# A change to a kernel

A Trainium2 kernel in raw Bass. Each change is traced through the code before it is run; then its result is given, and at the end why.

## The inputs

From the reference program:

~~~python
D_MODEL = 2048
BATCH = 1
SEQ = 256
DEPTH = 2
PLE_DIM = 256
N_BRANCH = 3
BRANCH_W = D_MODEL // 2
W_A = BRANCH_W
S5_GROUP = 16
S5_GROUPS = W_A // S5_GROUP
S5_STATE = 64
S5_DT_MIN = 0.001
S5_DT_MAX = 0.1
W_B = BRANCH_W
HY_ORDER = 2
HY_EMB = 33
HY_FF = 64
HY_DECAY_TARGET = 0.01
HY_FAST_DECAY = 0.3
HY_SLOW_DECAY = 1.5
MLA_HEADS = BRANCH_W // 128
MLA_NOPE = 128
MLA_ROPE = 64
MLA_V = 128
MLA_Q_LORA = D_MODEL // 4
MLA_KV_LORA = D_MODEL // 4
W_C = MLA_HEADS * MLA_V
ROPE_BASE = 10000.0
Q_BLOCK = 128
LN_EPS = 1e-5
RMS_EPS = 1e-6
DEEPNORM_ALPHA = (2 * DEPTH) ** 0.25
DEEPNORM_BETA = (8 * DEPTH) ** -0.25
SPLIT_SIZES = (W_A, W_A, 3 * W_B, W_B, MLA_Q_LORA, MLA_KV_LORA, MLA_ROPE, W_C,
               N_BRANCH * D_MODEL, D_MODEL)
N_IN = sum(SPLIT_SIZES)
kernel_name = "hybrid_s5_hyena_mla_deepnorm_encoder"
~~~

The reference program's inputs, by name, type and shape:

~~~text
x: float32 [1, 256, 2048]
p: float32 [2, 1, 256, 256]
positions: int32 [1, 256]
w_in: float32 [2, 2048, 16448]
s5_lambda_re: float32 [2, 2, 64, 64]
s5_lambda_im: float32 [2, 2, 64, 64]
s5_log_dt: float32 [2, 2, 64]
s5_b_re: float32 [2, 2, 64, 64, 16]
s5_b_im: float32 [2, 2, 64, 64, 16]
s5_c_re: float32 [2, 2, 64, 16, 64]
s5_c_im: float32 [2, 2, 64, 16, 64]
s5_d: float32 [2, 1024]
s5_w_glu: float32 [2, 1024, 1024]
s5_b_glu: float32 [2, 1024]
hy_conv_w: float32 [2, 3, 3072]
hy_conv_b: float32 [2, 3072]
hy_w1: float32 [2, 33, 64]
hy_b1: float32 [2, 64]
hy_w2: float32 [2, 64, 64]
hy_b2: float32 [2, 64]
hy_freq: float32 [2, 2, 64]
hy_w3: float32 [2, 64, 4096]
hy_b3: float32 [2, 4096]
hy_bias: float32 [2, 2, 1024]
mla_q_norm: float32 [2, 512]
mla_w_uq: float32 [2, 512, 1536]
mla_kv_norm: float32 [2, 512]
mla_w_ukv: float32 [2, 512, 2048]
w_lift: float32 [2, 3, 1024, 2048]
w_out: float32 [2, 2048, 2048]
w_ple: float32 [2, 256, 2048]
ln_g: float32 [2, 2048]
ln_b: float32 [2, 2048]
~~~

## The kernel

This version passes the check below. Parts that the changes do not touch are left out, as marked.

~~~python
import math
from contextlib import ExitStack
import numpy as np
import concourse.bass as bass
from concourse import mybir
F32 = mybir.dt.float32
F32R = mybir.dt.float32r
I32 = mybir.dt.int32
ALU = mybir.AluOpType
ACT = mybir.ActivationFunctionType
AX = mybir.AxisListType.X
P = 128
T = 256
# ... lines 14 to 17 left out
WT = W // P
HEADS = 8
# ... lines 20 to 22 left out
PAIRS = 4
COLS = WT * DIRS * PAIRS
CHUNKS = 4
CW = 512
STEP = 4
# ... lines 28 to 37 left out
SCALE = 192 ** -0.5
# ... lines 39 to 47 left out
HALF_PI = math.pi / 2
# ... lines 49 to 53 left out
B_K = B_Q + 3
B_V = B_K + 2
# ... lines 56 to 66 left out
STAGES = ["ax", "s5", "glu", "mla", "lifta", "hyc", "lift", "ple", "out"]
FILLS = {
    "ax":   [4, 4, 0, 0, 0, 0, 0, 0],
    "s5":   [32, 32, 8, 8, 16, 8, 8, 8],
    "glu":  [1, 1, 1, 1, 0, 0, 0, 0],
    "mla":  [11, 11, 1, 1, 9, 9, 9, 9],
    "lifta": [4, 4, 4, 4, 0, 0, 0, 0],
    "hyc":  [4, 4, 6, 4, 18, 18, 18, 18],
    "lift": [4, 4, 4, 4, 0, 0, 0, 0],
    "ple":  [5, 5, 8, 8, 2, 2, 2, 2],
    "out":  [2, 2, 2, 2, 2, 2, 2, 2],
# ... lines 78 to 84 stand in the diff
def nth(layer, stage, bank, n):
    before = sum(FILLS[s][bank] for s in STAGES[:STAGES.index(stage)])
    return layer * PER_LAYER[bank] + (before + 1) + n
def read_out(layer, stage, bank, n):
    return nth(layer, stage, bank, n) + 1
# ... lines 90 to 102 left out
    def __init__(self, eng, sem, layer, per_layer, first=0):
        self.eng, self.sem, self.base, self.n, self.per = eng, sem, layer * per_layer + first, 0, per_layer
    def did(self, ins):
        ins.then_inc(self.sem, 1)
        self.n += 1
    def wait(self, back=0):
        self.eng.wait_ge(self.sem, self.base + (self.n - back))
# ... lines 110 to 119 left out
def trunk(nc, x, blocks, lp, ln, bc, w1, w2, b3, decay, feats, pT, pos, angles, consts, out):
    with ExitStack() as ctx:
        def sb(name, cols, parts=P, dt=F32):
            return ctx.enter_context(nc.sbuf_tensor(name, [parts, cols], dt))
        def sem(name):
            return ctx.enter_context(nc.semaphore(name))
        XX = sb("XX", 2 * DT * T, dt=F32R)
        XH, XL = XX[:, 0:DT * T], XX[:, DT * T:2 * DT * T]
        ring = sb("ring", RING * HALF)
        WH, WL = sb("WH", BLK, dt=F32R), sb("WL", BLK, dt=F32R)
# ... lines 130 to 136 stand in the diff
        sb("pad", 32)
        arena_at = nc.sbuf_base
        assert arena_at % 128 == 0, arena_at
        ARENA = nc.alloc_sbuf_tensor_at("ARENA", [P, 130 * T + T // 2], F32, offset=arena_at)
        def area(at, n):
            return ARENA[:, at * T:(at + n) * T]
# ... lines 143 to 160 left out
        PROJ = area(1, 64)
        PROJt = split(PROJ, 64)
        U = area(65, 8)
        Ut = split(U, WT)
        BC_AT = 49 * T
        U4 = area(73, 8)
# ... lines 167 to 169 left out
        E, EZ, ET, F, M = area(90, 4), area(94, 2), area(98, 4), area(102, 5), area(112, 1)
# ... lines 171 to 178 left out
        LRAW, GRAW = area(65, 3)[:, 0:640], area(68, 3)[:, 0:640]
        PA, PB = area(71, 1), area(72, 1)
        YAH, YAL, SIG = parts("YAH", 73, 8), parts("YAL", 81, 8), area(89, 8)
# ... lines 182 to 190 stand in the diff
        QN, QR, QT, KN = area(105, 8), area(113, 4), area(117, 4), area(121, 8)
        YC = area(51, 8)
        BC = area(0, 24)
# ... lines 194 to 196 left out
        ZT, YRE, TM = HH, ED, area(69, 4)
# ... lines 198 to 213 left out
        def tiles(buf, at, n, w=T):
            return buf[:, at:at + n * w].rearrange("p (n w) -> p n w", w=w)
# ... lines 216 to 223 left out
        psum_free = [sem(f"psum_free{b}") for b in range(8)]
# ... lines 225 to 240 left out
        f_ready, m_ready, s_ready = sem("f_ready"), sem("m_ready"), sem("s_ready")
        ys_written, y4_free, y_loaded = sem("ys_written"), sem("y4_free"), sem("y_loaded")
# ... lines 243 to 248 stand in the diff
        z_in, yf_ready, yb_ready = sem("z_in"), sem("yf_ready"), sem("yb_ready")
        direct_ready = sem("direct_ready")
# ... lines 251 to 258 left out
        def load_number(layer, block_, turn=0, per=0):
# ... lines 260 to 262 left out
        def split_number(layer, block_, turn=0, per=0):
# ... lines 264 to 271 left out
        def lift_a(k):
            return B_LIFTA + k
# ... lines 274 to 293 left out
        def make_wl_quarter(q, layer, *which):
            nc.vector.wait_ge(wh_ready[q], split_number(layer, *which))
            nc.vector.tensor_tensor(wl[q], raw(which[0], q), wh[q].bitcast(F32),
                                    ALU.subtract).then_inc(w_used[slot(which[0], q // 2)], 1)
        def make_wl(eng, vec, layer, *which, halves=(0, 1)):
            for half in halves:
                for q in (2 * half, 2 * half + 1):
                    eng.wait_ge(wh_ready[q], split_number(layer, *which))
                    vec.tensor_tensor(wl[q], raw(which[0], q), wh[q].bitcast(F32),
                                      ALU.subtract).then_inc(w_used[slot(which[0], half)], 1)
        @block.sync
        def _(sp):
# ... lines 306 to 316 left out
            for i in range(GROUPS):
                for b in (2 * i, 2 * i + 1):
                    sp.wait_ge(psum_free[b], read_out(DEPTH - 1, "out", b, 1))
# ... lines 320 to 322 left out
        def _(pool):
            g = nc.gpsimd
            pool.dma_start(U[:, 0:T].bitcast(I32), pos).then_inc(pos_loaded, 16)
            pool.dma_start(ANG[:], angles).then_inc(pos_loaded, 16)
# ... lines 327 to 330 left out
            for layer in range(DEPTH):
# ... lines 332 to 335 left out
                def load_input(m):
# ... lines 337 to 339 left out
                    for s_ in range(2):
                        for t in range(STEP):
                            rows = slice(64 * s_ + 16 * t, 64 * s_ + 16 * t + 16)
                            pool.dma_start(split(U4[rows, m * T:(m + 1) * T], 4), by_step[s_, t]).then_inc(u4_loaded, 16)
                for m in range(WT):
                    pool.wait_ge(psum_free[m % 2], read_out(layer, "ax", m % 2, m // 2))
# ... lines 346 to 349 left out
                def spread_lags(ct):
                    pool.wait_ge(psum_free[4], read_out(layer, "s5", 4, ct * 2 + 1))
# ... lines 352 to 354 left out
                    for s_ in range(2):
                        for t in range(STEP):
                            rows = slice(64 * s_ + 16 * t, 64 * s_ + 16 * t + 16)
                            pool.dma_start(split(M[rows, :], 4), by_half[s_][:, :, (STEP - 1 - t) * 16:(2 * STEP - 1 - t) * 16]).then_inc(m_ready, 16)
                def turn_outputs(ct):
                    for b in (6, 7):
                        pool.wait_ge(psum_free[b], read_out(layer, "s5", b, ct))
# ... lines 362 to 364 left out
                    by_group = y_scratch[ct].rearrange("(s t h) (q g c) -> q s g h t c", s=2, t=STEP, q=2, g=2)
                    for q in range(PAIRS):
                        for g_ in range(2):
                            rows = slice(32 * q + 16 * g_, 32 * q + 16 * g_ + 16)
                            pool.dma_start(split(U4[rows, ct * T:(ct + 1) * T], STEP), by_group[q // 2, q % 2, g_]).then_inc(y_loaded, 16)
                for ct in range(WT):
                    if ct:
                        turn_outputs(ct - 1)
                    spread_lags(ct)
                turn_outputs(WT - 1)
                pool.wait_ge(yl_ready, layer * 4 + 1)
                pool.dma_start(W1[0:33, :], w1[layer]).then_inc(late_loaded, 16)
                pool.dma_start(W2[0:64, :], w2[layer]).then_inc(late_loaded, 16)
                pool.dma_start(FE[0:33, :], feats).then_inc(late_loaded, 16)
                for c in range(CHUNKS):
                    if c:
                        pool.wait_ge(psum_free[7], read_out(layer, "hyc", 7, hyc((c - 1) // 2, "taps", (c - 1) % 2, 7)))
# ... lines 382 to 386 left out
                    if c == 0:
                        pool.wait_ge(psum_full[5], nth(layer, "mla", 5, 8))
                    elif c == 2:
                        pool.wait_ge(psum_free[7], read_out(layer, "hyc", 7, hyc(0, "inv", 1, 7)))
# ... lines 391 to 397 left out
        def round_phase(dve, st, src, k, r, last=None):
# ... lines 399 to 410 left out
        def _(dve):
# ... lines 412 to 445 left out
            pre.did(v.tensor_copy(U[:, T:2 * T], U[:, 0:T].bitcast(I32))); pre.wait()
            pre.did(v.tensor_scalar(U[:, 2 * T:3 * T], U[:, T:2 * T], ANG[:, 0:1], None, ALU.mult)); pre.wait()
# ... lines 448 to 452 left out
            for i in range(GROUPS):
                dve.wait_ge(xh_ready, i + 1)
                v.tensor_tensor(group(XL, i), group(RES, i), group(XH, i).bitcast(F32), ALU.subtract).then_inc(xl_ready, 1)
# ... lines 456 to 460 left out
            for layer in range(DEPTH):
                st = Steps(dve, dve_step, layer, DVE_STEPS)
                full = lambda b, s, n: dve.wait_ge(psum_full[b], nth(layer, s, b, n))
                out_of = lambda b, s, n: dve.wait_ge(psum_free[b], read_out(layer, s, b, n))
                free = lambda ins, b: ins.then_inc(psum_free[b], 1)
# ... lines 466 to 504 left out
                st.did(v.tensor_tensor(S[6], S[6], S[7], ALU.subtract)); st.wait()
# ... lines 506 to 517 left out
                st.did(v.tensor_tensor(lr[2], PA[:, 0:COLS], PB[:, 0:COLS], ALU.subtract)); st.wait()
# ... lines 519 to 522 left out
                def product(a, b, o, n, minus, plus):
# ... lines 524 to 527 left out
                    st.did(v.tensor_tensor(o_r, pa, pb, ALU.subtract)); st.wait()
# ... lines 529 to 560 left out
                for ct in range(WT):
                    def add_block(j):
                        tile_ = PROJ[:, bass.ds(ct * (8 * T) + j * T, T)]
                        dve.wait_ge(moved, layer * (9 * WT) + (ct * WT + (j + WT + 1)))
                        free(v.tensor_tensor(tile_, tile_, bank[j % 2][:, 0:T], ALU.add), j % 2)
# ... lines 566 to 584 left out
                    dve.wait_ge(psum_free[4], nth(layer, "s5", 4, ct * 2))
                    v.tensor_tensor(DIAG, con("eye16"), PAR[:, bass.ds(ct + LP["d"][0], 1)].to_broadcast([P, 16]), ALU.mult).then_inc(diag_ready, 1)
                    st.wait(2)
                    v.tensor_tensor(half(E, 0), half(T1, 0), half(T1, 1), ALU.subtract).then_inc(e_ready, 1)
# ... lines 589 to 599 left out
                    add_block(0)
                    st.wait()
                    v.tensor_tensor(half(CS, 1), half(T2, 1), half(T2, 0), ALU.subtract).then_inc(frac_ready, 1)
                    st.did(v.tensor_tensor(terms(T1, 5), cr, g_r, ALU.mult))
                    dve.wait_ge(frac_ready, layer * WT + (ct + 1))
# ... lines 605 to 610 stand in the diff
                            full(b, "s5", ct - 1)
                        else:
                            dve.wait_ge(psum_free[b], nth(layer, "s5", b, ct))
                    st.wait()
                    st.did(v.tensor_tensor(F[:, 0:40 * 16], ft[0], ft[1], ALU.subtract))
                    wl_for(2, 0)
                    st.wait()
# ... lines 618 to 624 stand in the diff
                    v.scalar_tensor_tensor(out=F[:, 40 * 16:80 * 16], in0=ft[0], scalar=-1.0, in1=ft[1],
                                           op0=ALU.mult, op1=ALU.subtract).then_inc(f_ready, 1)
                    wl_for(3, 0)
                    wl_for(3, 1)
                    wl_for(3, 2)
                    add_block(2)
# ... lines 631 to 677 left out
                    v.tensor_tensor(state(0), by_seg(half(V, 0)), by_seg(half(T2, 1)), ALU.subtract).then_inc(s_ready, 1)
                    wl_for(6, 2)
                    v.tensor_tensor(state(1), by_seg(half(T2, 0)), by_seg(half(V, 1)), ALU.add).then_inc(s_ready, 1)
                    wl_for(6, 3)
                    dve.wait_ge(s_ready, layer * (2 * WT) + (ct * 2 + 2))
# ... lines 683 to 690 left out
                for i in range(2):
# ... lines 692 to 697 left out
                    for j in range(LORA_T):
                        c = PROJt[:, 24 + i * LORA_T + j, :]
# ... lines 700 to 705 left out
                    v.tensor_tensor(split(CL[:, i * LORA_T * T:(i + 1) * LORA_T * T], 2), split(c, 2), high.bitcast(F32), ALU.subtract).then_inc(latent_ready, 1)
                dve.wait_ge(z_ready, layer * 3 + 1)
                for m in range(WT):
                    out_of(m // 2, "glu", 0)
                    st.did(v.tensor_tensor(SIG[:, m * T:(m + 1) * T], SIG[:, m * T:(m + 1) * T], PROJt[:, 34 + m, :], ALU.mult)); st.wait()
                for q in range(4):
                    make_wl_quarter(q, layer, after_q(q))
                full(3, "glu", 0)
# ... lines 714 to 732 stand in the diff
                out_of(1, "mla", 5)
# ... lines 734 to 748 stand in the diff
                    free(v.tensor_scalar(ARG[0], bank[i][:, 0:T], par(f"b{i + 1}"), par(f"freq{i}"), ALU.add, ALU.mult), i)
                    out_of(i, "mla", 10)
                    round_phase(dve, st, *ARG, arg_ready)
                dve.wait_ge(arg_ready, layer * 2 + 2)
                v.memset(B3, 0.0).then_inc(b3_cleared, 1)
                bct = tiles(BC, 0, 24)
                hh = HH.rearrange("p (q c) -> p q c", q=4)
                frt, fit, yret, yimt = (b.rearrange("p (m c) -> p m c", m=2) for b in (FRE, FIM, YRE, YIM))
                def short_conv(m):
                    u, o = PROJt[:, m, :], bct[:, m, :]
# ... lines 759 to 765 left out
                for h in range(HEADS):
# ... lines 767 to 820 left out
                def even_odd(o, c):
# ... lines 822 to 827 left out
                    v.tensor_tensor(ED[:, 2 * CW:4 * CW], b, f, ALU.subtract).then_inc(ed_ready, 1)
# ... lines 829 to 846 left out
                def product(o, m, half):
# ... lines 848 to 853 left out
                    t1, t3 = TM[:, 0:CW], TM[:, CW:2 * CW]
# ... lines 855 to 891 left out
                def yb_low(half):
                    part = slice(half * 4 * T, (half + 1) * 4 * T)
                    dve.wait_ge(yh_ready, layer * 4 + (3 + half))
                    v.tensor_tensor(YBL[:, part], BC[:, part], YBH[:, part].bitcast(F32), ALU.subtract).then_inc(yl_ready, 1)
# ... lines 896 to 903 left out
                for k in range(24):
# ... lines 905 to 908 left out
                    if s_ == 1 and o == 0:
                        dve.wait_ge(yh_ready, layer * 4 + 2)
                        v.tensor_tensor(YCL, YC, YCH.bitcast(F32), ALU.subtract).then_inc(yl_ready, 1)
# ... lines 912 to 997 left out
                def low_part(i):
                    dve.wait_ge(xh_ready, layer * GROUPS + (GROUPS + i + 1))
                    v.tensor_tensor(group(XL, i), group(RES, i), group(XH, i).bitcast(F32), ALU.subtract).then_inc(xl_ready, 1)
# ... lines 1001 to 1038 left out
                else:
                    channels(1)
                    make_wl_quarter(0, layer, NEXT)
                    low_part(0)
                    make_wl_quarter(1, layer, NEXT)
                    low_part(1)
                    channels(3)
                    make_wl_quarter(2, layer, NEXT)
                    low_part(2)
                    make_wl_quarter(3, layer, NEXT)
# ... lines 1049 to 1051 left out
        def _(act):
            a = nc.scalar
            for half in range(2):
# ... lines 1055 to 1061 stand in the diff
                a.activation(group(XH, i), group(RES, i), ACT.Copy).then_inc(xh_ready, 1)
            for layer in range(DEPTH):
                st = Steps(act, act_step, layer, ACT_STEPS)
                full = lambda b, s, n: act.wait_ge(psum_full[b], nth(layer, s, b, n))
                out_of = lambda b, s, n: act.wait_ge(psum_free[b], read_out(layer, s, b, n))
                free = lambda ins, b: ins.then_inc(psum_free[b], 1)
# ... lines 1068 to 1071 left out
                a.activation(S[9], S[5], ACT.Tanh, scale=0.5).then_inc(tanh_ready, 1)
                a.activation(S[10], S[6], ACT.Sin, scale=0.5).then_inc(tanh_ready, 1)
                a.activation(S[11], S[8], ACT.Sin, bias=half_pi, scale=-0.5).then_inc(tanh_ready, 1)
                for m in range(WT):
# ... lines 1076 to 1078 left out
                    full(m % 2, "ax", m // 2)
                    by_step = UP[m].rearrange("p (t c) -> p t c", t=STEP)
                    a.activation(by_step, bank[m % 2][:, T:2 * T].rearrange("p (c t) -> p t c", t=STEP), ACT.Copy).then_inc(moved, 1)
                    if m == 1:
                        act.wait_ge(consts_loaded, 16)
                        a.activation(EZ, CON[:, 0:2 * T], ACT.Copy, scale=0.0).then_inc(zeroed, 1)
                act.wait_ge(tanh_ready, layer * 3 + 3)
                def outputs_out(ct):
                    act.wait_ge(y4_free, layer * WT + (ct + 1))
                    for g in range(2):
# ... lines 1089 to 1094 stand in the diff
                        a.activation(PROJ[:, bass.ds(ct * (8 * T) + j * T, T)], bank[j % 2][:, T:2 * T], ACT.Copy).then_inc(moved, 1)
                    def turned(g):
                        full(4 + g, "s5", ct * (2, 1)[g])
                        free(a.activation(ET[:, g * CW:(g + 1) * CW], bank[4 + g][:, :], ACT.Copy), 4 + g)
                    def first_step(g, d):
                        rows, k = slice(64 * g, 64 * g + 64), (STEP - 1) * (1 - d)
                        into = EZ[rows, :].rearrange("p (r d q g h) -> p r d q g h", r=2, d=2, q=PAIRS, g=2)[:, :, d, :, g, :]
                        of = E[rows, :].rearrange("p (r d q k h) -> p r d q k h", r=2, d=2, q=PAIRS, k=STEP)[:, :, d, :, k, :]
                        return a.activation(into, of, ACT.Copy)
# ... lines 1104 to 1115 left out
                    a.activation(UC, U4[:, ct * T:(ct + 1) * T], ACT.Copy).then_inc(uc_ready, 1)
# ... lines 1117 to 1128 left out
                    a.activation(sin_, sin_, ACT.Sin, scale=-2 * PI_LOW)
                    st.wait()
                    make_wh(act, 1, layer, B_S5 + 3, ct, 8)
                    a.activation(cos_, cos_, ACT.Sin, bias=half_pi, scale=-2 * PI_LOW)
# ... lines 1133 to 1141 left out
                    split_high(4)
                    evict(4)
                    split_high(5)
# ... lines 1145 to 1150 stand in the diff
                        if ct == 4:
                            for b in (0, 1):
# ... lines 1153 to 1164 stand in the diff
                def silu(i):
                    z = PROJ[:, (34 + i * WT) * T:(42 + i * WT) * T]
                    a.activation(z, z, ACT.Silu).then_inc(z_ready, 1)
# ... lines 1168 to 1174 left out
                for m in range(12):
                    full(m % 2, "mla", m // 2)
                    dst = tiles(QN, 0, 8)[:, m, :] if m < 8 else tiles(QR, 0, 4)[:, m - 8, :]
                    free(a.activation(dst, bank[m % 2][:, 0:T], ACT.Copy), m % 2)
                    make_wh_quarter(act, m % 4, layer, after_q(m))
                act.wait_ge(glu_done, layer * 8 + 8)
                a.activation(YAH, U, ACT.Copy).then_inc(yh_ready, 1)
# ... lines 1182 to 1185 left out
                for t in range(2):
# ... lines 1187 to 1193 left out
                    a.activation(H2 if t else H1, ARG[2], ACT.Sin).then_inc(hid_ready, 1)
                for h in range(HEADS):
                    for i in range(2):
# ... lines 1197 to 1200 left out
                        free(a.activation(PR[:, i * T:(i + 1) * T], bank[4 + i][:, 0:T], ACT.Exp, bias=SM[:, i * 4 + 1:i * 4 + 2],
                                          scale=SCALE, accum_out=SM[:, i * 4 + 2:i * 4 + 3]), 4 + i)
                    for b in range(2):
# ... lines 1204 to 1207 left out
                        if h == 1:
                            act.wait_ge(qk_ready, layer * 2 + 2)
                        for t in range(2):
                            full(t, "lifta", h // 2)
                            act.wait_ge(psum_free[2 + t], nth(layer, "lifta", 2 + t, h // 2))
# ... lines 1213 to 1221 left out
                for k in range(24):
# ... lines 1223 to 1243 left out
                    if k % 6 == 3:
                        g = k // 6
                        for t in range(2):
# ... lines 1247 to 1249 left out
                            else:
                                act.wait_ge(psum_free[2 + t], nth(layer, "hyc", 2 + t, g))
                            free(a.activation(GA[:, t, :], bank[t][:, :], ACT.Sigmoid), t)
                    if s_ == 9:
                        full(7, "hyc", hyc(o, "fwd", 1, 7))
                        act.wait_ge(z_in, layer * ZIN + (26 if o else 24))
                        for m in range(8):
                            a.activation(HH[:, m * T:(m + 1) * T], BC[:, m * T:(m + 1) * T], ACT.Copy, scale=par("hy_bias", o * 8 + m)).then_inc(direct_ready, 1)
# ... lines 1258 to 1326 left out
        def _(pe):
            mm = nc.tensor.matmul
            for b in range(8):
                pe.sem_inc(psum_free[b], 1)
            for q in range(4):
                pe.sem_inc(parts_used[q], 1)
            for layer in range(DEPTH):
                def take_bank(b, stage, n):
                    pe.wait_ge(psum_free[b], nth(layer, stage, b, n))
                def out_of(b, stage, n):
                    pe.wait_ge(psum_free[b], read_out(layer, stage, b, n))
                def done(ins, b):
                    ins.then_inc(psum_full[b], 1)
                pending = []
                def release(ins):
                    if pending:
                        ins.then_inc(*pending.pop(0))
                def settle():
                    while pending:
                        pe.drain().then_inc(*pending.pop(0))
# ... lines 1347 to 1407 left out
                def wide_half(b, half, *which, ahead=None):
                    for i in range(8):
# ... lines 1410 to 1418 left out
                        ins = mm(bank[b][:, :], h, xx[:, :, k, :], start=(k == 0), stop=(k == DT - 1), skip_group_check=True)
                        release(ins)
                        ins = mm(bank[b][:, 0:T], l, xh[:, k, :], start=False, stop=(k == DT - 1), skip_group_check=True)
                        if i == 3:
                            ins.then_inc(parts_used[q], 1)
                        elif i < 7:
                            release(ins)
                    pending.append((parts_used[q], 1))
                    return ins
                def wide_block(b, *which, ahead=None):
                    wide_half(b, 0, *which)
                    done(wide_half(b, 1, *which, ahead=ahead), b)
# ... lines 1431 to 1437 stand in the diff
                    uc = lambda q, g: UC[:, (q // 2 * 2 + g) * HOPS:(q // 2 * 2 + g + 1) * HOPS]
                    halves = [slice(64 * g, 64 * g + 64) for g in range(2)]
# ... lines 1440 to 1446 left out
                    def turn():
                        for i in range(8):
                            for g in range(2):
                                ins = nc.tensor.transpose(bank[4 + g][:, i * 64:(i + 1) * 64], E[halves[g], i * P:(i + 1) * P], ident[halves[g], halves[g]])
                                if i == 7:
                                    done(ins, 4 + g)
                                else:
                                    release(ins)
# ... lines 1455 to 1501 left out
                    def states_made(ct):
                        pe.wait_ge(s_ready, layer * (2 * WT) + (ct * 2 + 2))
                    def outputs(ct):
                        pe.wait_ge(direct_done, layer * (2 * WT) + (ct * 2 + 2))
                        for q in range(2):
                            for d in range(2):
                                for r in range(2):
                                    for s_ in range(2):
                                        for g in range(2):
                                            f = part_of(F, r, d, 2 * q + s_, 80)[halves[g], (1 - d) * 16:(1 - d) * 16 + 64]
                                            x_ = part_of(SP, r, d, 2 * q + s_, SEG)[halves[g], 2 * d:2 * d + HOPS]
                                            ins = mm(bank[7 - g][halves[s_], q * HOPS:(q + 1) * HOPS], f, x_, start=False, stop=(d == 1 and r == 1), skip_group_check=True)
                                            if q == d == r == s_ == 1:
                                                done(ins, 7 - g)
                                            else:
                                                release(ins)
                    def all_made():
                        matrices_made()
# ... lines 1520 to 1528 stand in the diff
                        direct()
                    turn()
# ... lines 1531 to 1541 left out
                for i in range(2):
                    pe.wait_ge(sq_ready, layer * 8 + (4 * i + 4))
                    take_bank(4 + i, "mla", 0)
                    for j in range(LORA_T):
                        ins = mm(bank[4 + i][:, 0:T], ones, SQ[i * LORA_T + j], start=(j == 0), stop=(j == LORA_T - 1))
# ... lines 1547 to 1552 left out
                for k in range(WT):
                    w = unsplit(B_GLU + k // 2)
                    pe.wait_ge(gelu_ready, layer * WT + (k + 1))
# ... lines 1556 to 1590 left out
                for half in range(2):
# ... lines 1592 to 1594 left out
                    for k in range(LORA_T):
                        part_made(k, B_V + half)
                        for t in range(2):
                            hi, lo = ch[:, 1, k // 2, k % 2, token[t]], cl[:, LORA_T + k, token[t]]
                            for n, (x_, w_) in enumerate(((hi, wh), (lo, wh), (hi, wl))):
                                ins = mm(bank[b + t][:, :], x_, w_[k], start=(k == n == 0), stop=(k == LORA_T - 1 and n == 2))
                                if n < 2:
                                    release(ins)
                            if k == LORA_T - 1:
                                done(ins, b + t)
                            elif t:
                                ins.then_inc(parts_used[k], 1)
                            else:
                                release(ins)
                    pending.append((parts_used[LORA_T - 1], 1))
                pe.wait_ge(hid_ready, layer * 2 + 1)
                take_bank(1, "mla", 10)
                done(mm(bank[1][:, 0:T], W2[0:64, :], H1[0:64, :], start=True, stop=True), 1)
                pe.wait_ge(qk_ready, layer * 2 + 2)
                for b in (0, 1):
# ... lines 1615 to 1628 stand in the diff
                    for i in range(2):
                        pe.wait_ge(prob_ready, layer * 16 + (h * 2 + i + 1))
                        for kt_ in range(2):
                            ins = nc.tensor.transpose(bank[6][:, kt_ * T + i * P:kt_ * T + (i + 1) * P],
                                                      PR[:, i * T + kt_ * P:i * T + (kt_ + 1) * P], ident)
                    done(ins, 6)
# ... lines 1635 to 1637 left out
                    if h == 0:
                        for b in (2, 3, 7):
                            out_of(b, "mla", 0)
                    out_of(6, "mla", 1 + h)
                    take_bank(7, "mla", 1 + h)
                    for k in range(2):
                        ins = mm(bank[7][:, 0:T], VV[:, k * W + h * P:k * W + (h + 1) * P],
                                 PT[:, (h % 2) * 2 * T + k * T:(h % 2) * 2 * T + (k + 1) * T], start=(k == 0), stop=(k == 1))
# ... lines 1646 to 1799 left out
                for g in range(GROUPS):
                    for b in (2 * g, 2 * g + 1):
                        take_bank(b, "out", 1)
                    for m in range(4 * g, 4 * g + 4):
# ... lines 1804 to 1807 left out
                        if m % 2:
                            done(ins, b)
def block_of(tiles_):
    return np.concatenate(tiles_, axis=1)
def column_tiles(w, cols):
    return [w[k:k + P, cols] for k in range(0, w.shape[0], P)]
def weight_blocks(w_in, w_glu, w_uq, w_ukv, w3, w_lift, w_ple, w_out):
    seg = lambda at, m: slice(at + m * P, at + (m + 1) * P)
    a_x, a_z, b_u, b_z, c_q, c_kv, c_kr, c_z, gates, ple = np.cumsum(
        [0, W, W, 3 * W, W, 512, 512, 64, W, 3 * D])
    by_class = np.arange(P).reshape(2, 2, 32).transpose(1, 0, 2).reshape(-1)
    out = [block_of(column_tiles(w_in, a_x + m * P + by_class)) for m in range(WT)]
# ... lines 1820 to 1834 stand in the diff
        v_cols = (256 * heads[4 * half:4 * half + 4] + 128 + np.arange(P)).reshape(-1)
        out.append(block_of(column_tiles(w_ukv, v_cols)))
    lift = []
    rows_by_cols = lambda w, j, at: block_of([w[k * P:(k + 1) * P, at:at + CW] for k in range(4 * j, 4 * j + 4)])
    for n in range(3):
        for g in range(GROUPS):
            lift += [rows_by_cols(w_in, j, gates + n * D + g * CW) for j in range(4)]
# ... lines 1842 to 1844 left out
    out.append(np.concatenate([w3[:, :2 * W], w3[:, 2 * W:]], axis=0))
    out += lift[48:] + lift[24:48]
    out += [block_of(column_tiles(w_in, seg(ple, m))) for m in range(6, DT)]
    last = [rows_by_cols(w_out, j, g * CW) for g in range(GROUPS) for j in range(4)]
    out.append(last[0])
    out += [block_of(sum((column_tiles(w_ple, seg(0, m + i)) for i in range(8)), [])) for m in (0, 8)]
# ... lines 1851 to 1853 left out
def feature_tiles(a):
    return np.ascontiguousarray(np.moveaxis(a.reshape(-1, P), 1, 0))
def shape_constants():
    con = np.zeros((P, CP_N), np.float32)
    def put(name, a):
        con[:, CP[name][0]:CP[name][1]] = a
    t, f = np.arange(T)[:, None], np.arange(T)[None, :]
    ang = 2 * np.pi * (f + 0.5) * t / (2 * T)
    fold = lambda a: a[by_parity].reshape(2, P, T).transpose(1, 0, 2).reshape(P, 2 * T)
    order = np.concatenate([np.arange(P), 255 - np.arange(P)])
    by_parity = np.concatenate([np.arange(0, T, 2), np.arange(1, T, 2)])
# ... lines 1865 to 1868 left out
    put("token4", STEP * np.arange(HOPS))
    put("ident", np.eye(P))
    put("ones", 1.0)
# ... lines 1872 to 1878 stand in the diff
    bands = np.linspace(1e-4, 15, 16, dtype=np.float32)[None, :]
    feats = np.concatenate([tl, np.cos(bands * w), -np.sin(bands * w)], axis=-1).astype(np.float32)
    deltas = np.linspace(math.log(0.01) / 1.5, math.log(0.01) / 0.3, n_ch, dtype=np.float32)
    decay = np.exp(-tl * np.abs(deltas)).astype(np.float32)
    decay = decay[by_parity].reshape(2, P, CHUNKS, CW).transpose(2, 1, 0, 3).reshape(CHUNKS, P, 2 * CW)
    return con, angles, np.ascontiguousarray(feats[by_parity].T), np.ascontiguousarray(decay)
def kernel(x, p, positions, w_in, s5_lambda_re, s5_lambda_im, s5_log_dt, s5_b_re, s5_b_im, s5_c_re, s5_c_im,
# ... lines 1886 to 1889 left out
    def tile_rows(a):
        return np.ascontiguousarray(np.moveaxis(a.reshape(T, -1, P), (2, 1), (0, 1)).reshape(P, -1))
    def states(a):
        return a.reshape(DIRS, WT, PAIRS, 2, STATE).transpose(3, 4, 1, 0, 2).reshape(P, COLS)
    arrays = {k: np.asarray(v) for k, v in dict(
        x=x, p=p, positions=positions, w_in=w_in, lre=s5_lambda_re, lim=s5_lambda_im, ldt=s5_log_dt, b_re=s5_b_re,
# ... lines 1896 to 1900 left out
    con, angles, feats, decay = shape_constants()
# ... lines 1902 to 1912 left out
        ln.append(np.concatenate([feature_tiles(i[k][l]) for k in ("ln_g", "ln_b")], axis=1))
# ... lines 1914 to 1937 left out
~~~

## The check

Each version is built for the chip and then run in the instruction-level simulator with its race detector on. The run must end, and the outputs must be finite and agree with the reference within bounds. A version can fail by a data race, a semaphore race, a deadlock, NaN or inf, wrong values, a read of memory that it has not written, or a refusal by the build. The simulator fills memory that was never written with NaN and refuses most reads of bytes that still belong to an earlier tile. The race detector takes semaphore waits and drains, with what follows from them, as order. Queue order serves between TensorE's matmuls and transposes, except in the row-tile case below; on another engine it does not order a compute instruction's write after an earlier compute instruction's read, whatever the distance. It also counts as data races, when nothing orders them, two engines on one PSUM bank and 32-partition quadrant, reads included; two matmuls from different row tiles of one tiling mode into one bank and quadrant; and two Pool instructions in which different Q7 cores both read or both write the same 16 partitions, the cores being counted from each operand's start partition. A wait on an engine's compute instruction covers its earlier compute instructions. Most reads of SBUF or PSUM bytes last written under another tensor's name are refused, padding included.

## Change 1, to the kernel above

~~~diff
--- before.py
+++ after.py
@@ -78,7 +78,7 @@
 }
 ZIN = 24 + 2
 LAGS = 2 * STEP - 1
-DVE_STEPS, DVE_S5_STEPS = 431, 21
+DVE_STEPS, DVE_S5_STEPS = 425, 21
 SETUP_STEPS = 31
 ACT_STEPS, ACT_S5_STEPS = 8, 1
 PER_LAYER = [sum(FILLS[s][b] for s in STAGES) for b in range(8)]
@@ -130,7 +130,7 @@
         CON = sb("CON", CP_N)
         PAR = sb("PAR", LP_N)
         LNP = sb("LNP", 2 * DT)
-        ANG = sb("ANG", 2)
+        ANG = sb("ANG", 3)
         ROPE = sb("ROPE", 2 * T)
         NS = sb("NS", 16)[:]
         SM = sb("SM", 8)
@@ -182,9 +182,8 @@
         SQ = [area(at, 1) for at in (107, 108, 109, 110, 111, 97, 115, 129)]
         RS = area(113, 2)
         PR = area(71, 2)
-        ROT = area(65, 4)
         ROOTS = [area(117 + i, 1) for i in range(4)]
-        PT = area(89, 4)
+        PT, QS = area(89, 4), area(89, 4)
         KT, VV = area(93, 4), area(97, 8)
         CL, CH = parts("CL", 25, 8), parts("CH", 97, 8)
         ch, cl = CH.rearrange("p (a i k t) -> p i a k t", a=2, i=2, k=2), split(CL, 8)
@@ -243,6 +242,7 @@
         gelu_ready, z_ready, glu_done = sem("gelu_ready"), sem("z_ready"), sem("glu_done")
         sq_ready, latent_ready, qk_ready = sem("sq_ready"), sem("latent_ready"), sem("qk_ready")
         max_ready, prob_ready = sem("max_ready"), sem("prob_ready")
+        qs_loaded = sem("qs_loaded")
         arg_ready, hid_ready = sem("arg_ready"), sem("hid_ready")
         taps_ready, abs_ready, ed_ready = sem("taps_ready"), sem("abs_ready"), sem("ed_ready")
         sums_ready = sem("sums_ready")
@@ -605,6 +605,7 @@
                     wl_for(1, 2)
                     st.did(v.tensor_tensor(terms(T2, 5), ci, g_i, ALU.mult))
                     wl_for(1, 3)
+                    add_block(1)
                     ft = [b[:, 0:40 * 16] for b in (T1, T2)]
                     for b in (6, 7):
                         if ct:
@@ -618,7 +619,6 @@
                     wl_for(2, 1)
                     st.did(v.tensor_tensor(terms(T1, 5), cr, g_i, ALU.mult))
                     wl_for(2, 2)
-                    add_block(1)
                     st.did(v.tensor_tensor(terms(T2, 5), ci, g_r, ALU.mult))
                     wl_for(2, 3)
                     st.wait()
@@ -714,19 +714,19 @@
                 for m in range(WT):
                     v.tensor_tensor(Ut[:, m, :], Ut[:, m, :], SIG[:, m * T:(m + 1) * T], ALU.mult).then_inc(glu_done, 1)
                 cosr, sinr = ROPE[:, 0:T], ROPE[:, T:2 * T]
-                def rotate(x1, x2, n, o1, o2, t1, t2):
+                def rotate(step, x, swapped, n, o):
                     cb, sb_ = (c.unsqueeze(1).to_broadcast([P, n, T]) for c in (cosr, sinr))
-                    st.did(v.tensor_tensor(t1, x1, cb, ALU.mult))
-                    st.did(v.tensor_tensor(t2, x2, sb_, ALU.mult)); st.wait()
-                    st.did(v.tensor_tensor(o1, t1, t2, ALU.subtract)); st.wait()
-                    st.did(v.tensor_tensor(t1, x1, sb_, ALU.mult))
-                    st.did(v.tensor_tensor(t2, x2, cb, ALU.mult)); st.wait()
-                    v.tensor_tensor(o2, t1, t2, ALU.add).then_inc(qk_ready, 1)
+                    if step == 0:
+                        st.did(v.tensor_tensor(o, x, cb, ALU.mult))
+                    elif step == 1:
+                        st.did(v.tensor_tensor(swapped, swapped, sb_, ALU.mult))
+                    else:
+                        st.wait()
+                        v.tensor_tensor(o, o, swapped, ALU.add).then_inc(qk_ready, 1)
                 kt = tiles(KT, 0, 4)
                 dve.wait_ge(rope_ready, 1)
                 dve.wait_ge(glu_done, layer * 8 + 8)
-                rotate(PROJt[:, 32:33, :], PROJt[:, 33:34, :], 1, kt[:, 0:1, :], kt[:, 1:2, :], kt[:, 2:3, :], kt[:, 3:4, :])
-                qr, qt = tiles(QR, 0, 4), tiles(QT, 0, 4)
+                qr, qt, qs = tiles(QR, 0, 4), tiles(QT, 0, 4), tiles(QS, 0, 4)
                 for m in range(4, 12):
                     make_wl_quarter(m % 4, layer, after_q(m))
                 out_of(0, "mla", 5)
@@ -734,15 +734,24 @@
                 dve.wait_ge(yh_ready, layer * 4 + 1)
                 v.tensor_tensor(YAL, U, YAH.bitcast(F32), ALU.subtract).then_inc(yl_ready, 1)
                 dve.wait_ge(yl_ready, layer * 4 + 1)
-                tq = tiles(ROT, 0, 4)
                 for q in range(4):
                     make_wl_quarter(q, layer, after_k(q))
-                rotate(qr[:, 0:2, :], qr[:, 2:4, :], 2, qt[:, 0:2, :], qt[:, 2:4, :], tq[:, 0:2, :], tq[:, 2:4, :])
                 for q in range(4):
                     make_wl_quarter(q, layer, after_k(4 + q))
+                    if q < 3:
+                        rotate(q, PROJt[:, 32:33, :], PROJt[:, 33:34, :], 1, kt[:, 0:1, :])
+                dve.wait_ge(qs_loaded, layer * 64 + 64)
+                rotate(0, qr, qs, 4, qt)
+                make_wl_quarter(0, layer, B_V + 1)
+                rotate(1, qr, qs, 4, qt)
+                make_wl_quarter(1, layer, B_V + 1)
+                rotate(2, qr, qs, 4, qt)
                 dve.wait_ge(qk_ready, layer * 2 + 2)
                 for i in range(2):
-                    make_wl(dve, v, layer, lift_a(0) if i else B_V + 1)
+                    if i:
+                        make_wl(dve, v, layer, lift_a(0))
+                    else:
+                        make_wl(dve, v, layer, B_V + 1, halves=(1,))
                     full(i, "mla", 10)
                     if i:
                         dve.wait_ge(hid_ready, layer * 2 + 1)
@@ -1055,7 +1064,7 @@
                 make_wh(act, half, 0, B_AX)
             act.wait_ge(rope_arg, 9)
             act.wait_ge(pos_loaded, 32)
-            a.activation(ROPE[:, T:2 * T], U[:, 4 * T:5 * T], ACT.Sin)
+            a.activation(ROPE[:, T:2 * T], U[:, 4 * T:5 * T], ACT.Sin, scale=ANG[:, 2:3])
             a.activation(ROPE[:, 0:T], U[:, 5 * T:6 * T], ACT.Sin, bias=half_pi, scale=-1.0).then_inc(rope_ready, 1)
             for i in range(GROUPS):
                 act.wait_ge(x_loaded[i], 16)
@@ -1089,6 +1098,10 @@
                         full(7 - g, "s5", ct)
                         into = Y4.rearrange("p (q g c) -> p q g c", q=2, g=2)[:, :, g, :]
                         free(a.activation(into, split(bank[7 - g][:, 0:P], 2), ACT.Copy), 7 - g)
+                def gelu(k):
+                    act.wait_ge(y_loaded, layer * (128 * WT) + 128 * (k + 1))
+                    a.activation(Ut[:, k, :].rearrange("p (c t) -> p c t", t=STEP),
+                                 U4[:, k * T:(k + 1) * T].rearrange("p (t c) -> p c t", t=STEP), ACT.Gelu_apprx_tanh).then_inc(gelu_ready, 1)
                 for ct in range(WT):
                     def evict(j):
                         full(j % 2, "s5", ct * 4 + j // 2)
@@ -1145,6 +1158,10 @@
                     evict(5)
                     split_high(6)
                     evict(6)
+                    if ct == WT - 1:
+                        act.wait_ge(s_ready, layer * (2 * WT) + 2 * WT)
+                        for k in range(3):
+                            gelu(k)
                     split_high(7)
                     evict(7)
                     if 4 <= ct < 6:
@@ -1153,12 +1170,9 @@
                                 out_of(b, "s5", 15)
                         for k in range(4 * ct - 16, 4 * ct - 12):
                             a.activation(SQ[k], PROJ[:, (24 + k) * T:(25 + k) * T], ACT.Square).then_inc(sq_ready, 1)
-                act.wait_ge(s_ready, layer * (2 * WT) + 2 * WT)
                 outputs_out(WT - 1)
-                for ct in range(WT):
-                    act.wait_ge(y_loaded, layer * (128 * WT) + 128 * (ct + 1))
-                    a.activation(Ut[:, ct, :].rearrange("p (c t) -> p c t", t=STEP),
-                                 U4[:, ct * T:(ct + 1) * T].rearrange("p (t c) -> p c t", t=STEP), ACT.Gelu_apprx_tanh).then_inc(gelu_ready, 1)
+                for k in range(3, WT):
+                    gelu(k)
                 for i in range(2):
                     out_of(4 + i, "mla", 0)
                     a.activation(ROOTS[2 * i], RS[:, i * T:(i + 1) * T], ACT.Sqrt).then_inc(root_ready, 1)
@@ -1431,7 +1445,6 @@
                 for m in range(WT):
                     take_bank(m % 2, "ax", m // 2)
                     wide_block(m % 2, B_AX + m)
-                settle()
                 pe.wait_ge(consts_loaded, 16)
                 for ct in range(WT):
                     part_of = lambda buf, r, d, q, w: buf[:, (r * 8 + d * PAIRS + q) * w:(r * 8 + d * PAIRS + q + 1) * w]
@@ -1520,9 +1533,6 @@
                         if ct:
                             lags_spread(ct - 1)
                             states_made(ct - 1)
-                    if ct == 0:
-                        for b in (0, 1):
-                            out_of(b, "ax", 3)
                     block_at(0)
                     block_at(1, all_made)
                     if ct:
@@ -1615,14 +1625,13 @@
                     out_of(b, "mla", 9)
                 qn, qt, kn, kt = tiles(QN, 0, 8), tiles(QT, 0, 4), tiles(KN, 0, 8), tiles(KT, 0, 4)
                 for h in range(HEADS):
-                    r = slice(32 * (h % 4), 32 * (h % 4) + 32)
+                    r = slice(64 * (h % 2), 64 * (h % 2) + 64)
                     for i in range(2):
                         s = bank[4 + i][:, 0:T]
                         tok = slice(i * P, (i + 1) * P)
                         take_bank(4 + i, "mla", 1 + h)
                         release(mm(s, qn[:, h, tok], kn[:, h, :], start=True, stop=False))
-                        release(mm(s, qt[r, h // 4, tok], kt[r, 0, :], start=False, stop=False))
-                        done(mm(s, qt[r, 2 + h // 4, tok], kt[r, 1, :], start=False, stop=True), 4 + i)
+                        done(mm(s, qt[r, h // 2, tok], kt[r, 0, :], start=False, stop=True), 4 + i)
                     attention = lambda k: gated_block("lifta", k // 6, k % 6, (xh, xl), (split(YAH, WT), split(YAL, WT)), lift_a(k))
                     attention(3 * h)
                     take_bank(6, "mla", 1 + h)
@@ -1820,15 +1829,14 @@
     out += [block_of(column_tiles(w_in, seg(b_u, m))) for m in range(24)]
     out += [block_of(column_tiles(w_in, seg(c_q, m))) for m in range(4)]
     out += [block_of(column_tiles(w_in, seg(c_kv, m))) for m in range(4)]
-    out += [block_of(column_tiles(w_in, np.tile(np.arange(32), 4) + c_kr + 32 * i)) for i in range(2)]
+    out += [block_of(column_tiles(w_in, np.tile(np.roll(np.arange(64), 32 * i), 2) + c_kr)) for i in range(2)]
     out += [block_of(column_tiles(w_in, seg(z, m))) for z in (a_z, b_z, c_z) for m in range(WT)]
     out += [block_of(column_tiles(w_in, seg(ple, m))) for m in range(6)]
     out += [block_of([w_glu[(k + i) * P:(k + i + 1) * P] for i in range(2)]) for k in range(0, WT, 2)]
     heads = np.arange(HEADS)[:, None]
     q_cols = [192 * h + np.arange(P) for h in range(HEADS)]
-    for half in range(2):
-        for g in range(2):
-            q_cols.append((192 * heads[4 * g:4 * g + 4] + 128 + 32 * half + np.arange(32)).reshape(-1))
+    for h in range(0, HEADS, 2):
+        q_cols.append((192 * heads[h:h + 2] + 128 + np.arange(64)).reshape(-1))
     out += [block_of(sum((column_tiles(w_uq, q_cols[m + i]) for i in range(4)), [])) for m in range(0, 12, 4)]
     out += [block_of(sum((column_tiles(w_ukv, 256 * (m + i) + np.arange(P)) for i in range(4)), [])) for m in range(0, 8, 4)]
     for half in range(2):
@@ -1872,7 +1880,8 @@
     put("eye16", np.tile(np.eye(16), (2 * PAIRS, 1)))
     half = 32
     inv = np.float32(10000.0) ** (-np.arange(half, dtype=np.float32) / np.float32(half))
-    angles = np.stack([np.tile(inv, 4), np.full(P, HALF_PI, np.float32)], axis=1).astype(np.float32)
+    sign = np.tile(np.repeat([-1.0, 1.0], half), 2)
+    angles = np.stack([np.tile(inv, 4), np.full(P, HALF_PI, np.float32), sign], axis=1).astype(np.float32)
     n_ch = 2 * W
     tl = np.linspace(0.0, 1.0, T, dtype=np.float32)[:, None]
     w = np.float32(2.0 * math.pi) * np.arange(T, dtype=np.float32)[:, None] / np.float32(T)
~~~

### Trace

1. The hunks in order.
- `DVE_STEPS` goes from 431 to 425.
- `ANG` gets 3 columns.
- `ROT` goes, and `QS` is named on area(89, 4) beside `PT`.
- A new semaphore `qs_loaded` appears.
- `add_block(1)` moves up within the s5 loop on DVE.
- `rotate` becomes three steps over (x, swapped, o). The key rotation moves among the weight quarters, and the query rotation reads `qs` after a wait on `qs_loaded`.
- The ACT Sin for ROPE takes `scale=ANG[:, 2:3]`.
- `gelu(k)` is a helper, and k = 0..2 run inside ct = 7.
- PE drops `settle()` after ax and the two `out_of(b, "ax", 3)`.
- Attention scores use one K=64 matmul in place of two of K=32.
- The c_kr and q_cols packing changes, and `angles` gets a sign column.

2. Step count. The old `rotate` had five `st.did` calls, twice per layer, giving 10. The new one has one in step 0 and one in step 1, twice, giving 4. 431 - 6 = 425, so the constant agrees.

3. `ANG` with 3 columns. `angles` is stacked from three [128] arrays, giving [128, 3], and `pool.dma_start(ANG[:], angles)` writes all of them. ACT waits `pos_loaded` 32, the full count of both printed DMAs, before reading column 2. A [P,1] scale is a legal ScalarE operand. The sign is -1 on rows 0-31 and +1 on rows 32-63, repeated.

4. Key rotation values. Tile 32 holds c_kr columns 0..63 twice. Tile 33 holds `np.roll(np.arange(64), 32)`, which is 32..63 then 0..31. On rows 0-31, o = x1·cos + x2·(-sin); on rows 32-63, o = x2·cos + x1·sin. Both are the wanted rotation. Step 2 calls `st.wait()` after both products, so the DVE read-after-write is ordered. Steps 0, 1, 2 run at q = 0, 1, 2, and the last gives `qk_ready` its first increment. `KT` at 93..96 overlaps SIG at 89..96, and the retained `glu_done` wait at layer*8+8 covers the SIG reads.

5. Query packing. For h = 0, 2, 4, 6 the column list holds 64 rope columns of head h and then of head h+1, so head h lies in tile h//2 on rows 64*(h%2). The PE slices `qt[r, h // 2, tok]` and `kt[r, 0, :]` agree with that, with starts 0 or 64. Four tiles are still made, so the 12 `mla` evictions are unchanged.

6. Bank order after the removed PE waits. `out_of(b, "ax", 3)` waits for 1 + 3 + 1 = 5 in layer 0. `nth(0, "s5", b, 0)` is 4 + 1 + 0 = 5 as well, so a `take_bank` for the first s5 block demands the same value. The body of `block_at` is left out. Without `settle()`, the pending `parts_used` for the last quarter is attached to the next matmul that calls `release`, and that quarter is the last one a following block needs. The lines between are unseen, so no fault is shown here.

7. `add_block(1)` earlier. It waits `moved` for ct*8 + 10, which includes ACT's copy of block 1. Both the old and new places lie before the `f_ready` increment and after both `e_ready` and `frac_ready` work; only block 2 quarters are passed over. Does block 1 need any of those? They belong to a later block, so nothing printed makes a cycle.

8. Early gelu. At ct = 7, ACT waits `s_ready` for 16, then `y_loaded` for 128, 256 and 384 in layer 0. Those come from `turn_outputs(0..2)`, whose inputs were made in much earlier trips. DVE reaches the last `s_ready` around `wl_for(6, 2)`, and ACT has already issued `split_high(6)`. The total of eight gelu increments stays.

9. Now the new operand `QS`: who writes it? DVE executes `dve.wait_ge(qs_loaded, layer * 64 + 64)`, so layer 0 needs 64, which would be four DMAs of 16. The swapped query halves would have to be copied from `QR` across partitions, 32 rows each. A search of the diff for `qs_loaded` gives exactly two places: the `sem("qs_loaded")` declaration and this wait. A search for `QS` gives the area definition and `tiles(QS, 0, 4)`. No `dma_start`, no `.then_inc(qs_loaded, ...)` and no `sem_inc` is added.

10. Could an unseen line hold the increment? Before the change the name `qs_loaded` did not exist, so an unprinted unchanged line cannot use it. The hunk offsets also leave no room for inserted lines. After the semaphore hunk the offset is 0, and the next hunk is `-605 +605`. That span holds the whole sync and Pool bodies. After the rotate hunk the offset is +9, and the next hunk is `-1055 +1064`. After the ACT hunks it is +14, matching `-1431 +1445`. No hunk on sync or Pool exists.

11. Consequence. The semaphore stays at 0. DVE stops at the wait for 64 in layer 0, before `rotate(0, qr, qs, 4, qt)`. `qk_ready` stays at 1, and PE stops at `pe.wait_ge(qk_ready, layer * 2 + 2)`, needing 2. ACT and Pool then lack DVE's later results, and sync waits for the last `out` banks. Nothing can release DVE. The stale bytes of `SIG` that an unfilled `QS` would hold are never read, because the wait precedes its first read.

12. Weighing. The missing increment is certain on every schedule. The removed PE waits and the early `add_block(1)` rest partly on unprinted lines and show no earlier fault. The key rotation, sign column and head slices are consistent. The forecast is a hang in layer 0 at DVE's wait on `qs_loaded`.

Verdict before the run: it deadlocks (chance of passing: 3 in 100).

### Result

The version deadlocked.

~~~text
DeadlockException: Deadlock detected!
simulate(): machine quiescent with 50 timeline(s) still parked — deadlock:
  core 0 I-16104: parked on SemWait { wait: SyncWait { sync_type: semaphore, id: 104, ant_name: Some("w_used0"), wait_mode: sem_ge_imm, wait_value: Some(83), wait_reg: None }, receive_overhead_ns: 29 }
  core 0 I-16123
~~~

## Trying a fix

Step 9 found it: `qs_loaded` has a wait for 64 but no increment. I-16104, parked at `w_used0` >= 83, likely awaits ring uses DVE never reaches; the message is cut after I-16123. Four Pool copies of 16 must fill `QS`; the `yl_ready` wait already follows `QR`'s evictions.

~~~diff
--- before.py
+++ after.py
@@ -374,4 +374,7 @@
                 turn_outputs(WT - 1)
                 pool.wait_ge(yl_ready, layer * 4 + 1)
+                for r in range(4):
+                    other = r + 1 - 2 * (r % 2)
+                    pool.dma_start(QS[32 * r:32 * r + 32, :], QR[32 * other:32 * other + 32, :]).then_inc(qs_loaded, 16)
                 pool.dma_start(W1[0:33, :], w1[layer]).then_inc(late_loaded, 16)
                 pool.dma_start(W2[0:64, :], w2[layer]).then_inc(late_loaded, 16)
~~~

Four copies give 64 per layer. `yl_ready` follows DVE's waits for both last `mla` 5 evictions and for `glu_done`, so `QR` is whole and `SIG` is read. `PT` is written only after the scores, hence after `qk_ready`. No added wait can close a cycle. The remaining risks are a left-out buffer sharing area(89, 4) and later faults hidden by the hang, such as the early gelu or the dropped settle; these seem smaller. Chance of passing: 83 in 100.

The patched version passed the check.

The run confirms that four copies of 16 on `qs_loaded` end the hang with right values; the patched version was not run on a chip. The patch cures the fault: `QS` now holds the swapped halves. The early gelu and the dropped `settle()` were not tested alone. The copies could also follow the three late loads. "Four Pool copies" is one choice of queue.

## Why change 1 failed

The deciding rule, that a wait for a count needs increments that reach it, comes from the code. The Trainium skill's page on debugging hangs lists unsatisfiable semaphore waits as a cause of hangs, so a chip would hang as well (not run). Before the change `rotate` took both halves from separate `QR` tiles on the same partitions, so no copy and no semaphore for one were needed.

The trace in hindsight. Step 9 decided it, by searching for a writer of `QS` and an increment of `qs_loaded`; step 10 closed the left-out lines soundly by hunk offsets.

Step 7 is false in "only block 2 quarters are passed over": the move also passes the waits on banks 6 and 7, two `st.wait()` calls, the first `F` subtraction and the `terms(T1, 5)` product.

Step 11 is likely false in "PE stops at `pe.wait_ge(qk_ready, layer * 2 + 2)`": the V matmuls for `B_V + 1` come earlier and need `wl` quarters DVE never makes. It also missed the `w_used` stall. Its "sync waits for the last `out` banks" is likely false too: if the ring loads stand in the left-out lines of the sync body, before its `out` waits, sync is parked on `w_used0` and never reaches those waits.

Steps 6 and 7 rested partly on left-out lines. The patched version keeps both edits and passes, which settles those doubts for the check.

To carry over. When a change adds a wait, list every increment of its semaphore, and check that those which do not themselves depend on the wait reach the waited value. When it adds a reader of a buffer, find the writer of the bytes it reads. Hunk offsets can show that no left-out line was added, and an unchanged line cannot increment a semaphore whose name is new unless a new line hands it that semaphore.
